# Two-layer decoder with latent attention, gated linear recurrence and product-key experts

A Trainium2 kernel in raw Bass, and a series of changes to it. Each change is traced through the code, then its result is given.

The kernel keeps 512 tokens of width 1024 on chip and streams weight tiles through a ring of four slots, where ACT makes a high part of each tile and the Pool engine or DVE makes the low part. The first layer is latent attention and the second a gated recurrence computed per head in eight levels; each is followed by a product-key expert layer, which runs three token tiles densely over all keys and the last tile by gathered rows. In the recurrence Pool takes differences of cumulated log gates into `diff`, ACT exponentiates them, DVE scales keys and queries into `xx`, PE multiplies, and DVE masks the result into `a_sb` for the `values` matmuls. Most large buffers are cuts of one arena, and PSUM banks are handed out by `Banks`, which records for each key the bank's earlier key. Ordering between engines comes from counted semaphores such as `level_x`, `level_exp`, `a_used` and the `freed` counts.

## The inputs

The reference program's inputs, by name, type and shape:

~~~text
x: float32 [1, 512, 1024]
positions: int32 [1, 512]
ln_mix: float32 [2, 1024]
ln_ffn: float32 [2, 1024]
ln_final: float32 [1024]
mla_w_in: float32 [1, 1024, 704]
mla_q_norm: float32 [1, 384]
mla_w_q_up: float32 [1, 384, 1536]
mla_kv_norm: float32 [1, 256]
mla_w_kv_up: float32 [1, 256, 2048]
mla_w_out: float32 [1, 1024, 1024]
hg_w_in: float32 [1, 1024, 4096]
hg_lb: float32 [2, 1024]
hg_out_norm: float32 [1, 1024]
hg_w_out: float32 [1, 1024, 1024]
peer_w_q: float32 [2, 1024, 2048]
peer_sub_keys: float32 [2, 8, 2, 128, 128]
peer_u: float32 [2, 16384, 1024]
peer_v: float32 [2, 16384, 1024]
~~~

## The kernel

This version passes the check below. Parts that the changes do not touch are left out, as marked.

~~~python
from contextlib import ExitStack
import numpy as np
import concourse.bass as bass
from concourse import mybir
ALU = mybir.AluOpType
ACT = mybir.ActivationFunctionType
AX = mybir.AxisListType
F32 = mybir.dt.float32
F32R = mybir.dt.float32r
BF16 = mybir.dt.bfloat16
F16 = mybir.dt.float16
I32 = mybir.dt.int32
U32 = mybir.dt.uint32
P = 128
SEQ, DM = 512, 1024
TT = SEQ // P
KC = DM // P
HEADS = 8
EPS = 1e-6
Q_LORA, KV_LORA, NOPE, ROPE = 384, 256, 128, 64
QC, VC = Q_LORA // P, KV_LORA // P
ATT_SCALE = float(NOPE + ROPE) ** -0.5
THETA = 10000.0
NKEYS, TOPK = 128, 16
HK = HEADS * TOPK
AHEAD = 3
LEVELS = 7
STAIRS = 8 * TOPK + 8
LOWEST = -3.0e38
SMALLEST_F = 2.0 ** -63
INV_2PI = 1.0 / (2.0 * np.pi)
ROUNDER = 12582912.0
TWO_PI = [6.28125, 0.0019350051879882812]
TWO_PI.append(2.0 * np.pi - TWO_PI[0] - TWO_PI[1])
PI_BELOW = 3.1415925
RING = 4
GF = 4
GG = NKEYS // GF
DENSE_T = TT - 1
D = DENSE_T * P
FAR = TT - 1
QUADS = D // 4
HALF_QUADS = 8
HALF_TOK = 4 * HALF_QUADS
HALVES = QUADS // HALF_QUADS
ROWS = 6
EARLY_ROWS = 4
FIRST_GATHER = 12
FIRST_DVE_LOW = 28
ROUTES_AT = 32
FIRST_QUAD, END_QUAD = 36, 116
STREAM = [("z", 7), ("q_up", 6), ("k_up", 2), ("v_up", 2), ("mla_out", 8),
          ("pq0", 16), ("u0", NKEYS), ("v0", NKEYS),
          ("hg_q", 8), ("hg_f", 8), ("hg_g", 8), ("hg_i", 8), ("hg_out", 8),
          ("pq1", 16), ("u1", NKEYS), ("v1", NKEYS)]
BASE, N_TILES = {}, 0
for _name, _n in STREAM:
    BASE[_name] = N_TILES
    N_TILES += _n
C_ID, C_ONE, C_IOTA, C_CAUSAL, C_INV, C_SGN, C_COLS = 0, 128, 256, 384, 512, 513, 514
G_NAMES = [("mix0", KC), ("ffn0", KC), ("mix1", KC), ("ffn1", KC), ("q", QC), ("kv", VC), ("out", KC),
           ("lb0", KC), ("lb1", KC)]
G_AT, G_COLS = {}, 0
# ... lines 64 to 66 left out
ARENA = 26272
M_LEVEL, M_IOTA, M_PAIR, M_COLS = SEQ, SEQ + 8 * P, SEQ + 9 * P, SEQ + 9 * P + 2 * TOPK
GATE_UNIT = 4096.0
def quads_before(tile):
    return QUADS * min(max(tile - FIRST_QUAD, 0), END_QUAD - FIRST_QUAD) // (END_QUAD - FIRST_QUAD)
def dots_before(tile):
    first = FIRST_DVE_LOW - RING + 1
    return HK * min(max(tile - first, 0), NKEYS - first) // (NKEYS - first)
def dots_done_by(count):
    return next(t for t in range(NKEYS) if dots_before(t + 1) >= count)
def low_by_dve(n):
    return any(BASE[f"u{k}"] + FIRST_DVE_LOW <= n < BASE[f"v{k}"] + NKEYS for k in range(2))
def lows_before(n):
    return sum(not low_by_dve(k) for k in range(n)), sum(low_by_dve(k) for k in range(n))
# ... lines 81 to 86 left out
    def add(self, key, frees, tile=None, banks=tuple(range(8))):
        n = self.turn.get(banks, 0)
        self.turn[banks] = n + 1
        bank = self.bank[key] = banks[n % len(banks)]
        self.before[key] = self.last.get(bank)
        self.last[bank] = key
        if tile is None:
            self.signals += 1
            self.ready[key] = ("ps_ready", self.signals)
        else:
            self.ready[key] = ("tile_used", tile + 1)
        self.count[frees] += 1
        self.frees[key] = (frees, self.count[frees])
def recurrence():
    for n in range(8 * HEADS + 2):
        h, p = divmod(n, 8)
        if n < 8 * HEADS:
            if p == 1:
                yield "kd", h, 0
            yield "a", h, p
            if p == 2:
                yield "st", h, 0
        if n >= 2:
            yield ("values", *divmod(n - 2, 8))
            if (n - 2) % 8 == 7:
                yield "ho", (n - 2) // 8, 0
        if n % 8 == 0 and n >= 16:
            yield "hss", n // 8 - 2, 0
    yield "hss", HEADS - 1, 0
def plan():
    b = Banks()
    def norm(k):
        for c in range(KC):
            b.add(("xT", k, c), "dve")
    def eight(name, last_tile, frees):
        for n in range(8):
            b.add((name, n), frees, last_tile if n == 7 else None)
# ... lines 124 to 156 left out
    for n in range(8):
        b.add(("hg_q", n), "act", BASE["hg_q"] + n)
    for n in range(8):
        b.add(("hg_f", n), "act", BASE["hg_f"] + n)
    for n in range(8):
        b.add(("hg_g", n), "act", BASE["hg_g"] + n)
    eight("hg_i", BASE["hg_i"] + 7, "act")
    for what, h, p in recurrence():
        if what == "a":
            b.add(("a", h, p), "dve", None, (0, 1, 2, 3))
        elif what != "values":
            b.add((what, h), *{"kd": ("kd", None, (4,)), "st": ("state", None, (5,)),
                               "ho": ("act", None, (6, 7)), "hss": ("sum", None, (5,))}[what])
    eight("hg_out", BASE["hg_out"] + 7, "dve")
    peer(1)
    return b
def model(nc, x, pos, consts, masks, gains, fgain, frows, mla_t, hg_t, pq_t, keys_t, u_t, u_rows, v_t, out):
    jobs = plan()
    ctx = ExitStack()
    with ctx:
        def sb(name, shape, dt=F32):
            return ctx.enter_context(nc.sbuf_tensor(name, shape, dt))
        sems = {}
        def sem(name):
            if name not in sems:
                sems[name] = ctx.enter_context(nc.semaphore(name))
            return sems[name]
        acts_dram = nc.dram_tensor("acts_dram", [NKEYS, P, D], F32, kind="Internal").ap()
        gates_dram = nc.dram_tensor("gates_dram", [GG, P, HALVES, GF, HALF_TOK], F32, kind="Internal").ap()
        PS = ctx.enter_context(nc.psum_tensor("PS", [P, 8, 512], F32))
# ... lines 187 to 207 left out
        level_mask = [mask[:, SEQ + P * n:SEQ + P * (n + 1)] for n in range(8)]
        def f32(ap):
            return ap.bitcast(F32)
        def cut(offset, *shape):
            n = int(np.prod(shape))
            ap = arena[:, offset:offset + n]
            if len(shape) == 1:
                return ap
            names = "abcd"[:len(shape)]
            return ap.rearrange(f"p ({' '.join(names)}) -> p {' '.join(names)}", **dict(zip(names, shape)))
# ... lines 218 to 249 left out
        routeT = cut(16032, 4 * D).bitcast(F16).rearrange("p (n t w) -> p n t w", n=4, w=2)
        onehot1 = cut(17568, 1024).bitcast(F16).rearrange("p (o t e) -> p o t e", o=2, t=8)
        same2 = cut(18592, 512).bitcast(F16).rearrange("p (t e) -> p t e", t=8)
        onehot2 = cut(19104, 2048).bitcast(F16).rearrange("p (o n t e) -> p o n t e", o=2, n=2, t=8)
        product = cut(17568, RING, D)
        far_gain = cut(17568, DM)
        far_x = cut(21152, DM)
        row = [cut(22176 + DM * n, DM) for n in range(EARLY_ROWS)]
        row += [cut(11264 + DM * n, DM) for n in range(ROWS - EARLY_ROWS)]
        gq, gk, gb, gg_, gv = (cut(4096 * n, HEADS, SEQ) for n in range(5))
        vrec = gv.rearrange("p a b -> p (a b)").rearrange("p (t d) -> p t d", t=TT)
        R0 = 20480
        e_all, diff, xx = cut(R0, 2, SEQ), cut(R0 + 1024, 2, SEQ), cut(R0 + 2048, 2, SEQ)
        kdec, kdT = cut(R0 + 3072, SEQ), cut(R0 + 3584, TT, P)
        a_sb = cut(R0 + 4096, 2, SEQ)
        state = cut(R0 + 5120, 3, P)
        lbt = cut(R0 + 5504, 4, KC)
        final_gain = cut(0, DM)
        final = cut(1024, TT, DM)
# ... lines 269 to 281 left out
        onehots = sem("onehots")
        def chunked(ap):
            return ap.rearrange("p (c t) -> p c t", t=P)
        def PSb(key):
            return PS[:, jobs.bank[key], :]
        def ready(eng, key):
            name, count = jobs.ready[key]
            eng.wait_ge(sem(name), count)
        def free(ins, key):
            return ins.then_inc(freed[jobs.frees[key][0]], 1)
        def was_freed(eng, key):
            frees, count = jobs.frees[key]
            eng.wait_ge(freed[frees], count)
        def wait_low(eng, n):
            by_pool, by_dve = lows_before(n)
            if low_by_dve(n):
                eng.wait_ge(dve_low, by_dve + 1)
            else:
                eng.wait_ge(pool_low, by_pool + 1)
        def row_landed(eng, layer, k):
            per_layer = len(range(k % ROWS, 2 * HK, ROWS))
            eng.wait_ge(row_in[k % ROWS], 16 * (per_layer * layer + k // ROWS + 1))
        def row_consumed(eng, layer, k):
            if k < HK:
                eng.wait_ge(sem("dotted"), HK * layer + k + 1)
            else:
                eng.wait_ge(sem("far_added"), HK * layer + k - HK + 1)
        def product_at(ap, c):
            r, col = (c % RING % 2) * 4, D if c % RING < 2 else 0
            return ap[:, r:r + DENSE_T, col:col + P]
        u_at, v_at = u_rows, v_t.rearrange("l c p d -> (l c p) d")
        blocks = {
            "z": mla_t, "pq0": pq_t[0], "u0": u_t[0], "v0": v_t[0], "hg_q": hg_t, "pq1": pq_t[1],
            "u1": u_t[1], "v1": v_t[1],
        }
        block = ctx.enter_context(nc.Block())
        @block.sync
        def _(sp):
            def load_tile(n, src, slot):
                if n >= RING:
                    wait_low(sp, n - RING)
                sp.dma_start(w_raw[:, slot, :], src).then_inc(landed[slot], 16)
            def load_range(name, count, first=0):
                tiles = blocks[name]
                for k in range(first, first + count):
                    load_tile(BASE[name] + k, tiles[k], (BASE[name] + k) % RING)
# ... lines 328 to 333 left out
            load_range("z", 23, 2)
            sp.dma_start(mask_bits[:, :], masks).then_inc(sem("mask_in"), 16)
            def experts(layer):
                u, v = blocks[f"u{layer}"], blocks[f"v{layer}"]
                bu, bv = BASE[f"u{layer}"], BASE[f"v{layer}"]
                load_range(f"pq{layer}", RING)
                was_freed(sp, ("mla_out", 7) if layer == 0 else ("hg_out", 7))
                sp.dma_start(keysT, keys_t[layer]).then_inc(sem("keys_in"), 16)
                sp.dma_start(far_gain, frows[layer:layer + 1, :].partition_broadcast(P))\
                    .then_inc(sem("far_gain_in"), 16)
                load_range(f"pq{layer}", 16 - RING, RING)
                def store_act(c):
                    sp.wait_ge(gelu_done, NKEYS * layer + 4 + c + 1)
                    sp.dma_start(acts_dram[c], act_st[:, c % RING, :]).then_inc(act_stored[c % RING], 16)
                def store_gates(h):
                    sp.wait_ge(gate_moved, 4 + QUADS * layer + HALF_QUADS * (h + 1))
                    sp.dma_start(
                        gates_dram[:, :, h].rearrange("g p f t -> p g (f t)"),
                        gate_st[:, h % 2].rearrange("p g f t -> p g (f t)")).then_inc(gate_stored[h % 2], 16)
                def load_act(c):
                    sp.wait_ge(act_stored[c % RING], 16 * (NKEYS // RING * layer + c // RING + 1))
                    if c >= RING:
                        sp.wait_ge(sem("product_made"), NKEYS * layer + c - RING + 1)
                    sp.dma_start(act_ld[:, c % RING, :], acts_dram[c]).then_inc(act_loaded[c % RING], 16)
                def load_gates(g):
                    if g >= 2:
                        sp.wait_ge(sem("product_made"), NKEYS * layer + GF * (g - 1))
                    sp.dma_start(gate_ld[:, g % 2].rearrange("p h f t -> p (h f t)"),
                                 gates_dram[g].rearrange("p h f t -> p (h f t)")).then_inc(gate_loaded[g % 2], 16)
                stored = 0
                for s in range(2 * NKEYS + 8):
                    if s < NKEYS:
                        load_tile(bu + s, u[s], (bu + s) % RING)
                    elif s < 2 * NKEYS:
                        load_tile(bv + s - NKEYS, v[s - NKEYS], (bv + s - NKEYS) % RING)
                    if 8 <= s < NKEYS + 8:
                        store_act(s - 8)
                    if stored < HALVES and quads_before(s - 8) >= HALF_QUADS * (stored + 1):
                        store_gates(stored)
                        stored += 1
                    if s == NKEYS - 1:
                        for b in range(2):
                            sp.wait_ge(gate_stored[b], 16 * (HALVES // 2) * (layer + 1))
                        load_gates(0)
                    c = s - NKEYS - 1
                    if 0 <= c < NKEYS:
                        if c % GF == 2 and c // GF + 1 < GG:
                            load_gates(c // GF + 1)
                        load_act(c)
# ... lines 383 to 392 left out
        def _(pool):
            def lows(first, end):
                for n in range(first, end):
                    pool.wait_ge(hi_ready, n + 1)
                    pool.tensor_tensor(w_lo[:, n % RING, :], w_raw[:, n % RING, :], f32(w_hi[:, n % RING, :]),
                                       ALU.subtract).then_inc(pool_low, 1)
            def gather(layer, first, end):
                for k in range(first, end):
                    if k >= ROWS:
                        row_consumed(pool, layer, k - ROWS)
                    elif layer:
                        row_consumed(pool, layer - 1, 2 * HK - 1)
                    at = row_at[:, k % HK:k % HK + 1]
                    pool.indirect_dma_start(row[k % ROWS], None, u_at if k < HK else v_at,
                                            bass.IndirectOffsetOnAxis(ap=at, axis=0))\
                        .then_inc(row_in[k % ROWS], 16)
            def gathers(layer):
                bu = BASE[f"u{layer}"]
                pool.wait_ge(sem("row_at"), layer + 1)
                pool.wait_ge(sem("far_scaled"), layer + 1)
                gather(layer, 0, EARLY_ROWS)
                lows(bu + FIRST_GATHER, bu + FIRST_DVE_LOW)
                pool.wait_ge(sem("routed"), layer + 1)
                gather(layer, EARLY_ROWS, 2 * HK)
            def take_diff(n):
                h, k = divmod(n, 8)
                if n >= 2:
                    if (n - 2) % 8 == 0:
                        pool.wait_ge(sem("k_decayed"), (n - 2) // 8 + 1)
                    else:
                        pool.wait_ge(sem("level_x"), (n - 2) // 8 * LEVELS + (n - 2) % 8)
                d = diff[:, n % 2, :]
                if k == 0:
                    b4 = chunked(gb[:, h, :])
                    ins = pool.tensor_tensor(chunked(d), b4[:, :, P - 1:P].broadcast_to([P, TT, P]), b4,
                                             ALU.subtract)
                else:
                    m = P >> k
                    bb = gb[:, h, :].rearrange("p (b m) -> p b m", m=2 * m)
                    ins = pool.tensor_tensor(d.rearrange("p (b m) -> p b m", m=2 * m), bb,
                                             bb[:, :, m - 1:m].broadcast_to([P, SEQ // (2 * m), 2 * m]),
                                             ALU.subtract)
                ins.then_inc(sem("level_diff"), 1)
            lows(0, BASE["u0"] + FIRST_GATHER)
            gathers(0)
            lows(BASE["hg_q"], BASE["hg_out"] + RING - 1)
            pool.wait_ge(sem("cumulated"), HEADS)
            for n in range(2):
                take_diff(n)
# ... lines 442 to 447 left out
        def _(act):
            step = [0]
            def chain(ins):
                step[0] += 1
                ins.then_inc(sem("act_step"), 1)
                act.wait_ge(sem("act_step"), step[0])
            def high(n, slot, lap):
# ... lines 455 to 458 left out
            def next_high(n):
                if n + RING < N_TILES:
                    high(n + RING, n % RING, (n + RING) // RING)
# ... lines 462 to 474 left out
            def norm(k, last_tile=None):
                rstd_of_resid(k)
                if k == 0:
                    for n in range(RING):
                        high(n, n, 0)
                    act.wait_ge(sem("gain_in"), 16)
                elif last_tile is not None:
                    next_high(last_tile)
                for c in range(KC):
                    g = G_AT[["mix0", "ffn0", "mix1", "ffn1"][k]] + c
                    ready(act, ("xT", k, c))
                    act.activation(x_hi[:, c, :], PSb(("xT", k, c)), ACT.Copy,
                                   scale=gain[:, g:g + 1]).then_inc(sem("x_high"), 1)
            norm(0)
            for n in range(2):
# ... lines 490 to 531 left out
            def head_high(h):
                ready(act, ("o", h))
                act.activation(x_hi[:, h, :], PSb(("o", h)), ACT.Copy).then_inc(sem("o_high"), 1)
# ... lines 535 to 551 left out
            def experts(layer):
# ... lines 553 to 571 left out
                def gelu(c):
                    act.wait_ge(tile_used, bu + c + 1)
                    if c >= RING:
                        act.wait_ge(act_stored[c % RING], 16 * (NKEYS // RING * layer + c // RING))
                    elif layer:
                        act.wait_ge(act_stored[c % RING], 16 * (NKEYS // RING * layer))
                    act.activation(act_st[:, c % RING, :], PS[:, c % 4, 0:D], ACT.Gelu).then_inc(gelu_done, 1)
                def move_gates(q):
                    h, k = q // HALF_QUADS, q % HALF_QUADS
# ... lines 581 to 583 left out
                    act.activation(
                        gate_st[:, h % 2].rearrange("p g f t -> p (g f) t")[:, :, 4 * k:4 * k + 4],
                        PS[:, 4 + q % 4, :].rearrange("p (t e) -> p e t", t=4),
                        ACT.Copy, scale=1.0 / GATE_UNIT).then_inc(gate_moved, 1)
                def far_gelu_of(b):
                    part = slice(b * HK // 4, (b + 1) * HK // 4)
                    act.wait_ge(sem("dotted"), HK * layer + (b + 1) * HK // 4)
                    act.activation(far_gelu[:, part], far_act[:, part], ACT.Gelu).then_inc(sem("far_gelu"), 1)
                def product_high(c):
                    act.wait_ge(sem("product_made"), NKEYS * layer + c + 1)
                    if c % RING >= 2:
                        act.wait_ge(tile_used, bu + NKEYS)
                    if c >= RING:
                        act.wait_ge(tile_used, bv + c - RING + 1)
# ... lines 598 to 600 left out
                for s in range(2 * NKEYS):
                    if s == ROUTES_AT - 4:
                        act.wait_ge(sem("top_less_max"), TT * (layer + 1))
                        act.activation(top, top, ACT.Exp).then_inc(sem("top_exp"), 1)
                    if s < NKEYS:
                        for q in range(quads_before(s), quads_before(s + 1)):
# ... lines 607 to 624 left out
            for n in range(8):
                ready(act, ("hg_g", n))
                free(act.activation(gg_[:, n, :], PSb(("hg_g", n)), ACT.Silu), ("hg_g", n))
                next_high(BASE["hg_g"] + n)
            act.wait_ge(sem("bound_less_max"), 1)
            act.activation(lbt[:, 0:2, :], lbt[:, 0:2, :], ACT.Exp).then_inc(sem("bound_exp"), 1)
            for h in range(HEADS):
                act.wait_ge(sem("forget"), h + 1)
                if h >= 2:
                    act.wait_ge(sem("cumulated"), h - 1)
                act.activation(diff[:, h % 2, :], gb[:, h, :], ACT.Ln).then_inc(sem("forget_log"), 1)
            for n in range(8):
                next_high(BASE["hg_i"] + n)
            for n in range(8):
                ready(act, ("hg_i", n))
                free(act.activation(vrec[:, n // 2, (n % 2) * 512:(n % 2) * 512 + 512],
                                    PSb(("hg_i", n)), ACT.Copy), ("hg_i", n))
            def head_out(h):
                ready(act, ("ho", h))
                free(act.activation(gq[:, h, :], PSb(("ho", h)), ACT.Copy), ("ho", h))
            for h in range(HEADS):
                act.wait_ge(sem("cumulated"), h + 1)
                if h >= 2:
                    was_freed(act, ("st", h - 2))
                    act.wait_ge(sem("q_decayed"), h - 1)
                act.activation(e_all[:, h % 2, :], gb[:, h, :], ACT.Exp).then_inc(sem("decay"), 1)
                for k in range(8):
                    n = 8 * h + k
                    act.wait_ge(sem("level_diff"), n + 1)
                    d = diff[:, n % 2, :]
                    if k == 0:
                        act.activation(d, d, ACT.Exp).then_inc(sem("level_exp"), 1)
                        continue
                    d4 = d.rearrange("p (b s m) -> p b s m", s=2, m=P >> k)
                    act.activation(d4[:, :, 0], d4[:, :, 0], ACT.Exp, scale=-1.0)
                    act.activation(d4[:, :, 1], d4[:, :, 1], ACT.Exp).then_inc(sem("level_exp"), 1)
                    if k == 2:
                        ready(act, ("kd", h))
                        free(act.activation(kdT.rearrange("p a b -> p (a b)"), PSb(("kd", h)), ACT.Copy),
                             ("kd", h))
                    if k == 3 and h >= 1:
                        head_out(h - 1)
            def head_root(h):
                was_freed(act, ("hss", h))
                act.activation(gk[:, h, :], gk[:, h, :], ACT.Sqrt).then_inc(sem("head_root"), 1)
            def gated_high(h):
                act.wait_ge(sem("gated"), h + 1)
                act.activation(x_hi[:, h, :], gq[:, h, :], ACT.Copy).then_inc(sem("gated_high"), 1)
            head_root(0)
            head_root(1)
# ... lines 675 to 686 left out
        def _(dve):
            step = [0]
            def chain(ins):
                step[0] += 1
                ins.then_inc(sem("dve_step"), 1)
                dve.wait_ge(sem("dve_step"), step[0])
            def wide(ap, shape, at):
                return ap.unsqueeze(at).broadcast_to(shape)
            def mean_square(k, t):
                dve.wait_ge(sem("squares"), TT * k + t + 1)
                dve.tensor_scalar(stat[:, 4 + t:5 + t], stat[:, t:t + 1], 1.0 / DM, EPS, ALU.mult, ALU.add)\
                   .then_inc(sem("mean"), 1)
            def reciprocal_root(k, t):
                dve.wait_ge(sem("root"), TT * k + t + 1)
                chain(dve.reciprocal(stat[:, t:t + 1], stat[:, 8 + t:9 + t]))
            def scale_rows(k, t):
                reciprocal_root(k, t)
                dve.tensor_scalar(scaled[:, t, :], resid[:, t, :], stat[:, t:t + 1], None, ALU.mult)\
                   .then_inc(sem("scaled"), 1)
            def norm(k, name=None, scale=scale_rows):
                for t in range(TT + 2):
                    if name is not None and t < TT:
                        add_to_resid(name, t)
                    if 1 <= t <= TT:
                        mean_square(k, t - 1)
                    if t >= 2:
                        scale(k, t - 2)
                if scale is not scale_rows:
                    return
                for c in range(KC):
                    g = G_AT[["mix0", "ffn0", "mix1", "ffn1"][k]] + c
                    dve.wait_ge(sem("x_high"), KC * k + c + 1)
                    free(dve.scalar_tensor_tensor(x_lo[:, c, :], PSb(("xT", k, c)), gain[:, g:g + 1],
                                                  f32(x_hi[:, c, :]), ALU.mult, ALU.subtract),
                         ("xT", k, c))
# ... lines 722 to 751 left out
            chain(dve.tensor_scalar(sinT, sinT, const[:, C_SGN:C_SGN + 1], None, ALU.mult))
            def rotate(dst, raw, swapped, key):
                if raw is not None:
                    chain(dve.tensor_tensor(dst, raw, cosT, ALU.mult))
# ... lines 756 to 822 left out
            free(dve.tensor_tensor(x_lo[:, h, :], PSb(("o", h)), f32(x_hi[:, h, :]), ALU.subtract), ("o", h))
            def sixteen(values, places, source, groups):
                for half in range(2):
                    part = slice(8 * half, 8 * half + 8)
# ... lines 827 to 868 left out
            def experts(layer):
# ... lines 870 to 887 left out
                def gates():
                    dve.wait_ge(sem("top_exp"), layer + 1)
                    flat = top.rearrange("p t h k -> p (t h) k")
                    chain(dve.tensor_reduce(gsum, flat, AX.X, ALU.add))
                    chain(dve.reciprocal(gsum, gsum))
                    dve.tensor_tensor(flat, flat, wide(gsum, [P, TT * HEADS, TOPK], 2), ALU.mult)\
                       .then_inc(sem("gates"), 1)
                def routes():
                    def twice(bank):
                        return wide(PS[:, bank, 0:D], [P, D, 2], 2)
# ... lines 898 to 905 left out
                def make_onehots(o):
# ... lines 907 to 910 left out
                    def slots(n):
                        return wide(routeT[:, n, 8 * o:8 * o + 8], full, 2)
                    def pairs(ap):
                        return ap.rearrange("p t (e w) -> p t e w", w=2)
                    if o or layer:
# ... lines 916 to 919 left out
                    dve.tensor_tensor(pairs(onehot2[:, o % 2, 1]), pairs(same2), slots(3), ALU.mult)\
                       .then_inc(onehots, 1)
                def low(n):
                    dve.wait_ge(hi_ready, n + 1)
                    dve.tensor_tensor(w_lo[:, n % RING, :], w_raw[:, n % RING, :], f32(w_hi[:, n % RING, :]),
                                      ALU.subtract).then_inc(dve_low, 1)
# ... lines 926 to 930 left out
                def far_weights(b):
                    part = slice(b * HK // 4, (b + 1) * HK // 4)
                    dve.wait_ge(sem("far_gelu"), 4 * layer + b + 1)
                    chain(dve.tensor_tensor(far_w[:, part], far_gelu[:, part],
                                            top[:, FAR].rearrange("p h k -> p (h k)")[:, part], ALU.mult))
                def far_add(k):
                    row_landed(dve, layer, HK + k)
                    r = row[(HK + k) % ROWS]
                    if k:
                        dve.wait_ge(sem("far_added"), HK * layer + k)
                    dve.scalar_tensor_tensor(resid[:, FAR, :], r, far_w[:, k:k + 1], resid[:, FAR, :],
                                             ALU.mult, ALU.add).then_inc(sem("far_added"), 1)
# ... lines 943 to 950 left out
                    dve.tensor_tensor(product[:, c % RING, :].rearrange(tokens, t=HALF_TOK),
                                      act_ld[:, c % RING, :].rearrange(tokens, t=HALF_TOK),
                                      gate_ld[:, g % 2, :, c % GF, :], ALU.mult).then_inc(sem("product_made"), 1)
                def product_low(c):
                    dve.wait_ge(sem("product_high"), NKEYS * layer + c + 1)
                    dve.tensor_tensor(product_at(x_lo, c), product[:, c % RING, :].rearrange("p (t n) -> p t n", n=P),
                                      product_at(f32(x_hi), c), ALU.subtract).then_inc(sem("product_low"), 1)
                octet = 0
                for s in range(FIRST_DVE_LOW - RING + 1, 2 * NKEYS):
                    if s + RING - 1 < 2 * NKEYS:
                        low(bu + s + RING - 1)
                    if s == ROUTES_AT - 4:
                        gates()
                    if s == ROUTES_AT + 1:
                        routes()
                    while octet < QUADS // 2 and 2 * octet < quads_before(s + 2):
                        make_onehots(octet)
                        octet += 1
                    if 0 <= s - (NKEYS - 2) < NKEYS:
                        product_low(s - (NKEYS - 2))
                    if 0 <= s - (NKEYS - 3) < NKEYS:
                        make_product(s - (NKEYS - 3))
                    for k in range(dots_before(s), dots_before(s + 1)):
                        far_dot(k)
                    for b in range(4):
                        if s == dots_done_by((b + 1) * HK // 4) + 3:
                            far_weights(b)
                    if s >= NKEYS:
                        far_add(s - NKEYS)
            experts(0)
            norm(2, "v0")
            dve.tensor_tensor(lbt[:, 2, :], gain[:, G_AT["lb0"]:G_AT["lb0"] + KC],
                              gain[:, G_AT["lb1"]:G_AT["lb1"] + KC], ALU.max).then_inc(sem("bound"), 1)
            dve.wait_ge(sem("bound"), 1)
            both = gain[:, G_AT["lb0"]:G_AT["lb0"] + 2 * KC].rearrange("p (s k) -> p s k", s=2)
            dve.tensor_tensor(lbt[:, 0:2, :], both, wide(lbt[:, 2, :], [P, 2, KC], 1), ALU.subtract)\
               .then_inc(sem("bound_less_max"), 1)
            dve.wait_ge(sem("bound_exp"), 1)
            chain(dve.tensor_tensor(lbt[:, 2, :], lbt[:, 0, :], lbt[:, 1, :], ALU.add))
# ... lines 990 to 994 left out
            for h in range(HEADS):
                was_freed(dve, ("hg_f", h))
                chain(dve.tensor_scalar(gb[:, h, :], gb[:, h, :], lbt[:, 3, h:h + 1], lbt[:, 1, h:h + 1],
                                        ALU.mult, ALU.add))
                chain(dve.tensor_scalar(gk[:, h, :], gb[:, h, :], -1.0, 1.0, ALU.mult, ALU.add))
                dve.tensor_scalar(gb[:, h, :], gb[:, h, :], SMALLEST_F, None, ALU.max)\
                   .then_inc(sem("forget"), 1)
            dve.wait_ge(sem("mask_in"), 16)
            for h in range(HEADS):
                dve.wait_ge(sem("forget_log"), h + 1)
                dve.tensor_tensor_scan(gb[:, h, :], keep, diff[:, h % 2, :], 0.0, ALU.mult, ALU.add)\
                   .then_inc(sem("cumulated"), 1)
            dve.wait_ge(sem("cumulated"), HEADS)
            def scale_level(n):
                h, k = divmod(n, 8)
                d = diff[:, n % 2, :]
                dve.wait_ge(sem("level_exp"), n + 1)
                if k == 0:
                    dve.tensor_tensor(kdec, gk[:, h, :], d, ALU.mult).then_inc(sem("k_decayed"), 1)
                    return
                x = h * LEVELS + k - 1
                if x >= 2:
                    ready(dve, ("a", (x - 2) // LEVELS, (x - 2) % LEVELS + 1))
                def halves(ap):
                    return ap.rearrange("p (b s m) -> p b s m", s=2, m=P >> k)
                for half, src in enumerate((gk, gq)):
                    ins = dve.tensor_tensor(halves(xx[:, x % 2, :])[:, :, half],
                                            halves(src[:, h, :])[:, :, half], halves(d)[:, :, half], ALU.mult)
                ins.then_inc(sem("level_x"), 1)
            def mask_level(n):
                h, p = divmod(n, 8)
                ready(dve, ("a", h, p))
                if n >= 2:
                    dve.wait_ge(sem("a_used"), n - 1)
                w = P // 2 if p else P
                free(dve.tensor_tensor(a_sb[:, n % 2, 0:TT * w].rearrange("p (c t) -> p c t", t=w),
                                       PSb(("a", h, p))[:, 0:TT * w].rearrange("p (c t) -> p c t", t=w),
                                       level_mask[(p - 1) % 8][:, 0:w].unsqueeze(1).broadcast_to([P, TT, w]),
                                       ALU.mult), ("a", h, p))
            def states(h):
                ready(dve, ("st", h))
                st = PSb(("st", h))
                if h >= 1:
                    ready(dve, ("ho", h - 1))
                chain(dve.tensor_copy(state[:, 0, :], st[:, 0:P]))
                for c in (1, 2):
                    ins = dve.scalar_tensor_tensor(state[:, c, :], state[:, c - 1, :],
                                                   e_all[:, h % 2, c * P + P - 1:c * P + P],
                                                   st[:, c * P:(c + 1) * P], ALU.mult, ALU.add)
                    chain(ins) if c == 1 else free(ins, ("st", h))
            def head_square(h):
                was_freed(dve, ("ho", h))
                dve.tensor_tensor(gk[:, h, :], gq[:, h, :], gq[:, h, :], ALU.mult).then_inc(sem("head_sq"), 1)
                dve.wait_ge(sem("head_sq"), h + 1)
                was_freed(dve, ("hg_g", h))
                g = G_AT["out"] + h
                chain(dve.scalar_tensor_tensor(gq[:, h, :], gq[:, h, :], gain[:, g:g + 1], gg_[:, h, :],
                                               ALU.mult, ALU.mult))
            def head_mean(h):
                ready(dve, ("hss", h))
                free(dve.tensor_scalar(gk[:, h, :], PSb(("hss", h)), 1.0 / P, EPS, ALU.mult, ALU.add),
                     ("hss", h))
            def gated_low(h):
                dve.wait_ge(sem("gated_high"), h + 1)
                dve.tensor_tensor(x_lo[:, h, :], gq[:, h, :], f32(x_hi[:, h, :]), ALU.subtract)\
                   .then_inc(sem("gated_low"), 1)
            for n in range(8 * HEADS):
# ... lines 1062 to 1072 left out
                if k == 7:
                    dve.wait_ge(sem("level_x"), (h + 1) * LEVELS)
                    dve.tensor_tensor(gq[:, h, :], gq[:, h, :], e_all[:, h % 2, :], ALU.mult)\
                       .then_inc(sem("q_decayed"), 1)
            mask_level(8 * HEADS - 2)
            mask_level(8 * HEADS - 1)
            for h in range(HEADS):
# ... lines 1080 to 1084 left out
                chain(dve.reciprocal(gk[:, h, :], gk[:, h, :]))
                dve.tensor_tensor(gq[:, h, :], gq[:, h, :], gk[:, h, :], ALU.mult).then_inc(sem("gated"), 1)
                if h >= 1:
                    gated_low(h - 1)
# ... lines 1089 to 1100 left out
        def _(pe):
            def begin(key):
                if jobs.before[key] is not None:
                    was_freed(pe, jobs.before[key])
            def end(mm, key):
                mm.then_inc(sem(jobs.ready[key][0]), 1)
# ... lines 1107 to 1143 left out
            def norm(k):
                for t in range(TT):
                    pe.wait_ge(sem("scaled"), TT * k + t + 1)
                    for c in range(KC):
                        if t == 0:
                            begin(("xT", k, c))
                        mm = pe.transpose(PSb(("xT", k, c))[:, t * P:(t + 1) * P],
                                          scaled[:, t, c * P:(c + 1) * P], ident)
                        if t == TT - 1:
                            end(mm, ("xT", k, c))
# ... lines 1154 to 1214 left out
            def experts(layer):
# ... lines 1216 to 1252 left out
                for c in range(NKEYS):
                    if c == ROUTES_AT:
                        route_rows()
                    for q in range(quads_before(c), quads_before(c + 1)):
                        spread(q)
                    wait_low(pe, bu + c)
                    pe.wait_ge(gelu_done, NKEYS * layer + c + 1)
                    across(PS[:, c % 4, 0:D], (bu + c) % RING).then_inc(tile_used, 1)
                pe.wait_ge(gate_moved, QUADS * (layer + 1) + 4)
                for c in range(NKEYS):
# ... lines 1263 to 1282 left out
            was_freed(pe, ("hg_i", 7))
            def upper(ap, p):
                return ap.rearrange("p (b s m) -> p b s m", s=2, m=P >> p)[:, :, 1]
            for what, h, p in recurrence():
                if what == "kd":
                    begin(("kd", h))
                    pe.wait_ge(sem("k_decayed"), h + 1)
                    for c in range(TT):
                        mm = pe.transpose(PSb(("kd", h))[:, c * P:(c + 1) * P], kdec[:, c * P:(c + 1) * P],
                                          ident)
                    end(mm, ("kd", h))
                elif what == "a":
                    begin(("a", h, p))
                    x = h * LEVELS + p - 1
                    if p:
                        pe.wait_ge(sem("level_x"), x + 1)
                    for c in range(TT):
                        t = slice(c * P, (c + 1) * P)
                        if p:
                            both = xx[:, x % 2, t]
                            mm = pe.matmul(PSb(("a", h, p))[:, c * P // 2:(c + 1) * P // 2], both,
                                           upper(both, p), start=True, stop=True)
                        else:
                            mm = pe.matmul(PSb(("a", h, p))[:, t], gk[:, h, t], gq[:, h, t], start=True,
                                           stop=True)
                    end(mm, ("a", h, p))
                elif what == "st":
                    begin(("st", h))
                    was_freed(pe, ("kd", h))
                    for c in range(TT - 1):
                        mm = pe.matmul(PSb(("st", h))[:, c * P:(c + 1) * P], kdT[:, c, :],
                                       vrec[:, c, h * P:(h + 1) * P], start=True, stop=True)
                    end(mm, ("st", h))
                elif what == "hss":
                    begin(("hss", h))
                    pe.wait_ge(sem("head_sq"), h + 1)
                    end(pe.matmul(PSb(("hss", h)), ones, gk[:, h, :], start=True, stop=True), ("hss", h))
                elif what == "values":
                    if p == 0:
                        begin(("ho", h))
                    was_freed(pe, ("a", h, p))
                    for c in range(TT):
                        w = P // 2 if p else P
                        dst = PSb(("ho", h))[:, c * P:(c + 1) * P]
                        mm = pe.matmul(upper(dst, p) if p else dst, vrec[:, c, h * P:(h + 1) * P],
                                       a_sb[:, (8 * h + p) % 2, c * w:(c + 1) * w],
                                       start=p == 0 and c == 0, stop=False, skip_group_check=True)
                    mm.then_inc(sem("a_used"), 1)
                else:
                    was_freed(pe, ("st", h))
                    pe.wait_ge(sem("q_decayed"), h + 1)
                    for c in range(1, TT):
                        t = slice(c * P, (c + 1) * P)
                        mm = pe.matmul(PSb(("ho", h))[:, t], state[:, c - 1, :], gq[:, h, t], start=False,
                                       stop=c == TT - 1, skip_group_check=True)
                    end(mm, ("ho", h))
            token_major("hg_out", 8, 0, lambda kc: pe.wait_ge(sem("gated_low"), kc + 1))
            experts(1)
def _constants():
# ... lines 1342 to 1344 left out
    c[:, C_IOTA:C_IOTA + P] = np.arange(P)
    c[:, C_CAUSAL:C_CAUSAL + P] = np.where(np.arange(P)[None, :] <= np.arange(P)[:, None], 0.0, -1e30)
    row = np.arange(P) % ROPE
    inv = np.float32(THETA) ** (-np.arange(0, ROPE, 2, dtype=np.float32) / np.float32(ROPE))
# ... lines 1349 to 1361 left out
def _across_tiles(w):
    n = w.shape[1]
    return w.reshape(KC, P, n // P, P).transpose(2, 1, 0, 3).reshape(n // P, P, KC * P)
def _block_tiles(w):
    k, n = w.shape
    b = w.reshape(k // P, P, n // P, P).transpose(2, 0, 1, 3).reshape(-1, 8, P, P)
    return b.transpose(0, 2, 1, 3).reshape(-1, P, 8 * P)
def _columns(g):
    return g.reshape(-1, P).T
def kernel(**inputs):
# ... lines 1372 to 1406 left out
    args = [nc.dram_tensor(k, v.shape, _mybir.dt.from_np(v.dtype), kind="ExternalInput").ap()
            for k, v in arrays.items()]
    args.append(nc.dram_tensor("out_0", (SEQ, DM), _mybir.dt.float32, kind="ExternalOutput").ap())
# ... lines 1410 to 1413 left out
~~~

## The check

Each version is built for the chip and then run in the instruction-level simulator with its race detector on. The run must end, and the outputs must be finite and agree with the reference within bounds. A version can fail by a data race (a PSUM bank conflict among them), a semaphore race, a deadlock, NaN or inf, wrong values, a read of memory that it has not written, or a refusal by the build. The simulator fills memory that was never written with NaN and refuses most reads of bytes that still belong to an earlier tile.

## Change 1, to the kernel above

This one passes the check and is taken as given; a later change starts from it.

~~~diff
--- before.py
+++ after.py
@@ -46,9 +46,9 @@
 ROWS = 6
 EARLY_ROWS = 4
 FIRST_GATHER = 12
-FIRST_DVE_LOW = 28
-ROUTES_AT = 32
-FIRST_QUAD, END_QUAD = 36, 116
+FIRST_DVE_LOW = 36
+ROUTES_AT = 38
+FIRST_QUAD, END_QUAD = 41, 118
 STREAM = [("z", 7), ("q_up", 6), ("k_up", 2), ("v_up", 2), ("mla_out", 8),
           ("pq0", 16), ("u0", NKEYS), ("v0", NKEYS),
           ("hg_q", 8), ("hg_f", 8), ("hg_g", 8), ("hg_i", 8), ("hg_out", 8),
@@ -957,8 +957,6 @@
                                       product_at(f32(x_hi), c), ALU.subtract).then_inc(sem("product_low"), 1)
                 octet = 0
                 for s in range(FIRST_DVE_LOW - RING + 1, 2 * NKEYS):
-                    if s + RING - 1 < 2 * NKEYS:
-                        low(bu + s + RING - 1)
                     if s == ROUTES_AT - 4:
                         gates()
                     if s == ROUTES_AT + 1:
@@ -977,6 +975,8 @@
                             far_weights(b)
                     if s >= NKEYS:
                         far_add(s - NKEYS)
+                    if s + RING - 1 < 2 * NKEYS:
+                        low(bu + s + RING - 1)
             experts(0)
             norm(2, "v0")
             dve.tensor_tensor(lbt[:, 2, :], gain[:, G_AT["lb0"]:G_AT["lb0"] + KC],
~~~

## Change 2, to the kernel above

This one passes the check and is taken as given; a later change starts from it.

~~~diff
--- before.py
+++ after.py
@@ -256,7 +256,11 @@
         far_x = cut(21152, DM)
         row = [cut(22176 + DM * n, DM) for n in range(EARLY_ROWS)]
         row += [cut(11264 + DM * n, DM) for n in range(ROWS - EARLY_ROWS)]
-        gq, gk, gb, gg_, gv = (cut(4096 * n, HEADS, SEQ) for n in range(5))
+        gk, gq, gb, gg_, gv = (cut(4096 * n, HEADS, SEQ) for n in range(5))
+        def keys_and_queries(h, m):
+            both = arena[:, h * SEQ:h * SEQ + SEQ]
+            return bass.AP(both.tensor, both.offset,
+                           [list(both.ap[0]), [2 * m, SEQ // (2 * m)], [HEADS * SEQ + m, 2], [1, m]])
         vrec = gv.rearrange("p a b -> p (a b)").rearrange("p (t d) -> p t d", t=TT)
         R0 = 20480
         e_all, diff, xx = cut(R0, 2, SEQ), cut(R0 + 1024, 2, SEQ), cut(R0 + 2048, 2, SEQ)
~~~

## Change 3, on top of change 2

~~~diff
--- before.py
+++ after.py
@@ -106,10 +106,9 @@
             yield "a", h, p
             if p == 2:
                 yield "st", h, 0
-        if n >= 2:
-            yield ("values", *divmod(n - 2, 8))
-            if (n - 2) % 8 == 7:
-                yield "ho", (n - 2) // 8, 0
+        if n >= 2 and (n - 2) % 8 == 7:
+            yield "values", (n - 2) // 8, 0
+            yield "ho", (n - 2) // 8, 0
         if n % 8 == 0 and n >= 16:
             yield "hss", n // 8 - 2, 0
     yield "hss", HEADS - 1, 0
@@ -1021,20 +1020,26 @@
                     ready(dve, ("a", (x - 2) // LEVELS, (x - 2) % LEVELS + 1))
                 def halves(ap):
                     return ap.rearrange("p (b s m) -> p b s m", s=2, m=P >> k)
-                for half, src in enumerate((gk, gq)):
-                    ins = dve.tensor_tensor(halves(xx[:, x % 2, :])[:, :, half],
-                                            halves(src[:, h, :])[:, :, half], halves(d)[:, :, half], ALU.mult)
-                ins.then_inc(sem("level_x"), 1)
+                dve.tensor_tensor(halves(xx[:, x % 2, :]), keys_and_queries(h, P >> k), halves(d), ALU.mult)\
+                   .then_inc(sem("level_x"), 1)
             def mask_level(n):
                 h, p = divmod(n, 8)
                 ready(dve, ("a", h, p))
-                if n >= 2:
-                    dve.wait_ge(sem("a_used"), n - 1)
-                w = P // 2 if p else P
-                free(dve.tensor_tensor(a_sb[:, n % 2, 0:TT * w].rearrange("p (c t) -> p c t", t=w),
-                                       PSb(("a", h, p))[:, 0:TT * w].rearrange("p (c t) -> p c t", t=w),
-                                       level_mask[(p - 1) % 8][:, 0:w].unsqueeze(1).broadcast_to([P, TT, w]),
-                                       ALU.mult), ("a", h, p))
+                if p == 0:
+                    if h >= 2:
+                        dve.wait_ge(sem("a_used"), h - 1)
+                    free(dve.tensor_tensor(chunked(a_sb[:, h % 2, :]), chunked(PSb(("a", h, p))),
+                                           level_mask[LEVELS].unsqueeze(1).broadcast_to([P, TT, P]), ALU.mult),
+                         ("a", h, p))
+                    return
+                was_freed(dve, ("a", h, p - 1))
+                m, half = P >> p, P // 2
+                blocks = half // m
+                kept = a_sb[:, h % 2, :].rearrange("p (c b s m) -> p c b s m", c=TT, s=2, m=m)[:, :, :, 1]
+                given = PSb(("a", h, p))[:, 0:TT * half].rearrange("p (c b m) -> p c b m", c=TT, m=m)
+                where = mask_bits[:, M_LEVEL + P * (p - 1):M_LEVEL + P * (p - 1) + half]
+                where = where.rearrange("p (b m) -> p b m", m=m).unsqueeze(1).broadcast_to([P, TT, blocks, m])
+                free(dve.copy_predicated(kept, where, given), ("a", h, p))
             def states(h):
                 ready(dve, ("st", h))
                 st = PSb(("st", h))
@@ -1322,15 +1327,12 @@
                     pe.wait_ge(sem("head_sq"), h + 1)
                     end(pe.matmul(PSb(("hss", h)), ones, gk[:, h, :], start=True, stop=True), ("hss", h))
                 elif what == "values":
-                    if p == 0:
-                        begin(("ho", h))
-                    was_freed(pe, ("a", h, p))
+                    begin(("ho", h))
+                    was_freed(pe, ("a", h, LEVELS))
                     for c in range(TT):
-                        w = P // 2 if p else P
-                        dst = PSb(("ho", h))[:, c * P:(c + 1) * P]
-                        mm = pe.matmul(upper(dst, p) if p else dst, vrec[:, c, h * P:(h + 1) * P],
-                                       a_sb[:, (8 * h + p) % 2, c * w:(c + 1) * w],
-                                       start=p == 0 and c == 0, stop=False, skip_group_check=True)
+                        t = slice(c * P, (c + 1) * P)
+                        mm = pe.matmul(PSb(("ho", h))[:, t], vrec[:, c, h * P:(h + 1) * P], a_sb[:, h % 2, t],
+                                       start=c == 0, stop=False, skip_group_check=True)
                     mm.then_inc(sem("a_used"), 1)
                 else:
                     was_freed(pe, ("st", h))
~~~

The change scales keys and queries in one tensor_tensor, merges a head's levels in a_sb with copy_predicated, and issues one values step per head. Two things are to be checked: whether kept, where and given name the same positions at each level, so that a_sb ends as the sum of masked levels, and whether a_used, counted per head, keeps a_sb[:, h % 2] unchanged until values has read it.

At level p PE multiplies by `upper(both, p)`, so each chunk c yields 64 columns ordered (b, m) with m = P >> p, and `given` reads 256 columns as (c, b, m). `kept` splits each 128-token chunk into (b, s, m) and takes s = 1, the same upper tokens in the same order. `where` takes the 64 mask columns of level p - 1, as the old multiply did, repeated over c. The p == 0 multiply writes all 512 columns first. A key in a lower half and a token in the upper half of one 2m block meet at a single m, so the levels fill different positions. `was_freed(dve, ("a", h, p - 1))` puts each write after the one before, so `a_sb` ends as the sum.

`values` raises `a_used` once per head, after waiting on `("a", h, LEVELS)`. At p == 0 with h >= 2, DVE waits for h - 1, which means `values` of head h - 2, the last reader of `a_sb[:, h % 2]`, is done. PE issues that step at n = 8h - 7, before `("a", h, 0)`, so the wait is met.

Verdict: it passes the check.

Result: the version passed the check.

## Change 4, on top of change 3

~~~diff
--- before.py
+++ after.py
@@ -46,9 +46,9 @@
 ROWS = 6
 EARLY_ROWS = 4
 FIRST_GATHER = 12
-FIRST_DVE_LOW = 28
-ROUTES_AT = 32
-FIRST_QUAD, END_QUAD = 36, 116
+FIRST_DVE_LOW = 36
+ROUTES_AT = 38
+FIRST_QUAD, END_QUAD = 41, 118
 STREAM = [("z", 7), ("q_up", 6), ("k_up", 2), ("v_up", 2), ("mla_out", 8),
           ("pq0", 16), ("u0", NKEYS), ("v0", NKEYS),
           ("hg_q", 8), ("hg_f", 8), ("hg_g", 8), ("hg_i", 8), ("hg_out", 8),
@@ -162,7 +162,7 @@
     eight("hg_i", BASE["hg_i"] + 7, "act")
     for what, h, p in recurrence():
         if what == "a":
-            b.add(("a", h, p), "dve", None, (0, 1, 2, 3))
+            b.add(("a", h, p), "dve", None, (0, 1))
         elif what != "values":
             b.add((what, h), *{"kd": ("kd", None, (4,)), "st": ("state", None, (5,)),
                                "ho": ("act", None, (6, 7)), "hss": ("sum", None, (5,))}[what])
@@ -309,6 +309,13 @@
                 eng.wait_ge(sem("dotted"), HK * layer + k + 1)
             else:
                 eng.wait_ge(sem("far_added"), HK * layer + k - HK + 1)
+        def scaling(n):
+            return PS[:, 2 + n % 2, :]
+        def scaling_used(eng, n):
+            if n >= 0 and n % 8 == 0:
+                eng.wait_ge(sem("k_decayed"), n // 8 + 1)
+            elif n >= 0:
+                eng.wait_ge(sem("level_x"), n // 8 * LEVELS + n % 8)
         def product_at(ap, c):
             r, col = (c % RING % 2) * 4, D if c % RING < 2 else 0
             return ap[:, r:r + DENSE_T, col:col + P]
@@ -420,10 +427,7 @@
             def take_diff(n):
                 h, k = divmod(n, 8)
                 if n >= 2:
-                    if (n - 2) % 8 == 0:
-                        pool.wait_ge(sem("k_decayed"), (n - 2) // 8 + 1)
-                    else:
-                        pool.wait_ge(sem("level_x"), (n - 2) // 8 * LEVELS + (n - 2) % 8)
+                    pool.wait_ge(sem("level_exp"), n - 1)
                 d = diff[:, n % 2, :]
                 if k == 0:
                     b4 = chunked(gb[:, h, :])
@@ -654,13 +658,16 @@
                 for k in range(8):
                     n = 8 * h + k
                     act.wait_ge(sem("level_diff"), n + 1)
+                    scaling_used(act, n - 2)
                     d = diff[:, n % 2, :]
                     if k == 0:
-                        act.activation(d, d, ACT.Exp).then_inc(sem("level_exp"), 1)
+                        act.activation(scaling(n), d, ACT.Exp).then_inc(sem("level_exp"), 1)
                         continue
-                    d4 = d.rearrange("p (b s m) -> p b s m", s=2, m=P >> k)
-                    act.activation(d4[:, :, 0], d4[:, :, 0], ACT.Exp, scale=-1.0)
-                    act.activation(d4[:, :, 1], d4[:, :, 1], ACT.Exp).then_inc(sem("level_exp"), 1)
+                    def halves(ap):
+                        return ap.rearrange("p (b s m) -> p b s m", s=2, m=P >> k)
+                    act.activation(halves(scaling(n))[:, :, 0], halves(d)[:, :, 0], ACT.Exp, scale=-1.0)
+                    act.activation(halves(scaling(n))[:, :, 1], halves(d)[:, :, 1], ACT.Exp)\
+                       .then_inc(sem("level_exp"), 1)
                     if k == 2:
                         ready(act, ("kd", h))
                         free(act.activation(kdT.rearrange("p a b -> p (a b)"), PSb(("kd", h)), ACT.Copy),
@@ -960,8 +967,6 @@
                                       product_at(f32(x_hi), c), ALU.subtract).then_inc(sem("product_low"), 1)
                 octet = 0
                 for s in range(FIRST_DVE_LOW - RING + 1, 2 * NKEYS):
-                    if s + RING - 1 < 2 * NKEYS:
-                        low(bu + s + RING - 1)
                     if s == ROUTES_AT - 4:
                         gates()
                     if s == ROUTES_AT + 1:
@@ -980,6 +985,8 @@
                             far_weights(b)
                     if s >= NKEYS:
                         far_add(s - NKEYS)
+                    if s + RING - 1 < 2 * NKEYS:
+                        low(bu + s + RING - 1)
             experts(0)
             norm(2, "v0")
             dve.tensor_tensor(lbt[:, 2, :], gain[:, G_AT["lb0"]:G_AT["lb0"] + KC],
@@ -1010,7 +1017,7 @@
             dve.wait_ge(sem("cumulated"), HEADS)
             def scale_level(n):
                 h, k = divmod(n, 8)
-                d = diff[:, n % 2, :]
+                d = scaling(n)
                 dve.wait_ge(sem("level_exp"), n + 1)
                 if k == 0:
                     dve.tensor_tensor(kdec, gk[:, h, :], d, ALU.mult).then_inc(sem("k_decayed"), 1)
~~~

The change makes ACT write its exponentials to PS banks 2 and 3, confines the "a" keys to banks 0 and 1, and moves low and its constants later. Two things are to be checked: whether the first writes to scaling(n) are ordered after the hg_i copies have finished reading those banks, and whether level_exp at n - 1 means that diff[:, n % 2] is free for take_diff(n).

`eight("hg_i", BASE["hg_i"] + 7, "act")` adds eight keys on the default tuple of eight banks, and `add` hands banks out in rotation, so one `hg_i` copy reads bank 2 and another bank 3. ACT makes these copies into `vrec`. `scaling(0)` is bank 2. Before writing it ACT waits for `cumulated` and for `level_diff` at 1; `scaling_used(act, -2)` emits nothing. `cumulated` follows the Ln activations, which ACT issues before the copies, and Pool's first `level_diff` follows `cumulated`. None of these waits implies that a copy is done: `was_freed(pe, ("hg_i", 7))` holds only PE. The Trainium skill's page "ScalarE: Activation LUTs" says back-to-back ACTIVATEs overlap, so issue order alone does not end the copy's read.

The Exp of step n - 2 raises `level_exp` to n - 1, and `scale_level` now reads `scaling(n)`, so in the level steps ACT is the only reader of `diff[:, n % 2]` and this place holds.

The first place breaks: the Exp of n = 0 writes bank 2 unordered after ACT's own `hg_i` read there. Bank 3 has the same gap at n = 1, met later.

Verdict: it fails with a data race.

Result: the version failed with a data race.

~~~text
RaceCondition: Single-core race (core 0)
WRITE(PS) without proper synchronization with prior op READ(PS) which is Activation instruction #915, but this WRITE is only synchronized with Activation instructions through #912.
Prior Instruction I-7807 : ACT Activation wait:S[ps_ready]>=155 out=[dt.float32@arena_set+16896:[[26272, 128], [1, 512]]] in=[dt.float32@PS_set+1024:[[4096, 128], [1, 512]], 0, 1, 0] func=ActivationFunctionType.Copy  update:S[act_freed]++1
Current Instruction I-7823 : ACT Activation wait:S[level_diff]>=1 out=[dt.float32@PS_set+1024:[[4096, 128], [1, 512]]] in=[dt.float32@arena_set+21504:[[26272, 128], [1, 512]], 0, 1, 0] func=ActivationFunctionType.Exp  update:S[level_exp]++1
~~~

## Change 5, on top of change 3

~~~diff
--- before.py
+++ after.py
@@ -1031,8 +1031,8 @@
                     free(dve.tensor_tensor(chunked(a_sb[:, h % 2, :]), chunked(PSb(("a", h, p))),
                                            level_mask[LEVELS].unsqueeze(1).broadcast_to([P, TT, P]), ALU.mult),
                          ("a", h, p))
+                    was_freed(dve, ("a", h, p))
                     return
-                was_freed(dve, ("a", h, p - 1))
                 m, half = P >> p, P // 2
                 blocks = half // m
                 kept = a_sb[:, h % 2, :].rearrange("p (c b s m) -> p c b s m", c=TT, s=2, m=m)[:, :, :, 1]
~~~

The change drops the was_freed wait before each copy_predicated of mask_level and puts one wait after the p == 0 multiply instead. Two things are to be checked: whether successive copy_predicated writes are ordered wherever their kept patterns overlap in a_sb, and whether the wait of values on ("a", h, LEVELS) implies that all eight writes of the head to a_sb have landed.

At p = 1, m is 64 and `kept` names columns 64 to 127 of each 128-column chunk of `a_sb[:, h % 2, :]`. At p = 2, m is 32 and it names columns 32 to 63 and 96 to 127, so both patterns hold columns 96 to 127. After the change, `mask_level` for p = 2 waits only on `ready(dve, ("a", h, 2))`. PE raises that after `level_x`, which `scale_level` increments, and after `begin`, which with four banks asks for the "a" key four steps back, or in head 0 at p = 2 for an `hg_i` key. Neither asks for the p = 1 copy. The Trainium skill's page "VectorE: DVE Perf Modes" says DRAIN is no data-visibility fence, so queue order does not stand in for a wait.

Each of a head's eight writes carries one `free`, and `values` waits for the count of `("a", h, LEVELS)`, the eighth, so PE does read after all eight.

That leaves the first place. The wait after the p == 0 multiply orders p = 1 behind it, but in head 0 the p = 2 copy writes columns that the p = 1 copy wrote, with no wait on that copy between them: a race on the arena.

Verdict: it fails with a data race.

Result: the version failed with a data race.

~~~text
RaceCondition: Single-core race (core 0)
WRITE(arena) without proper synchronization with prior op WRITE(arena) which is DVE instruction #1858, but this WRITE is only synchronized with DVE instructions through #1856.
Prior Instruction I-13694 : DVE CopyPredicated wait:S[ps_ready]>=163 out=[dt.float32@arena_set+24640:[[26272, 128], [128, 4], [1, 64]]] in=[dt.uint16@mask_bits_set+512:[[1696, 128], [0, 4], [1, 64]], dt.float32@PS_set+512:[[4096, 128], [1, 256]]]  update:S[dve_freed]++1
Current Instruction I-13699 : DVE CopyPredicated wait:S[ps_ready]>=164 out=[dt.float32@arena_set+24608:[[26272, 128], [64, 8], [1, 32]]] in=[dt.uint16@mask_bits_set+640:[[1696, 128], [0, 4], [1, 64]], dt.float32@PS_set+1024:[[4096, 128], [1, 256]]]  update:S[dve_freed]++1
Prior Instruction Traceback:
  File 
~~~

## Change 6, on top of change 3

~~~diff
--- before.py
+++ after.py
@@ -1020,8 +1020,10 @@
                     ready(dve, ("a", (x - 2) // LEVELS, (x - 2) % LEVELS + 1))
                 def halves(ap):
                     return ap.rearrange("p (b s m) -> p b s m", s=2, m=P >> k)
-                dve.tensor_tensor(halves(xx[:, x % 2, :]), keys_and_queries(h, P >> k), halves(d), ALU.mult)\
-                   .then_inc(sem("level_x"), 1)
+                for half, src in enumerate((gk, gq)):
+                    ins = dve.tensor_tensor(halves(xx[:, x % 2, :])[:, :, half],
+                                            halves(src[:, h, :])[:, :, half], halves(d)[:, :, half], ALU.mult)
+                ins.then_inc(sem("level_x"), 1)
             def mask_level(n):
                 h, p = divmod(n, 8)
                 ready(dve, ("a", h, p))
~~~

The change replaces the single tensor_tensor over keys_and_queries in scale_level with two, one from gk and one from gq, and leaves the merged a_sb path in place. Two things are to be checked: whether level_x, raised by the second instruction alone, also covers the first one's write to xx and read of diff, and whether the two fill xx exactly as keys_and_queries did.

For each k >= 1 the loop issues the `gk` instruction on half 0, then the `gq` instruction on half 1, and `ins` is the second. `level_x` therefore still rises once per level, seven times per head, as PE's `x + 1` and the count in `take_diff` expect. The Trainium skill's page "PSUM — Partial Sum Buffer" calls the VectorE queue strict FIFO and lets an attached increment fire on completion. The first instruction passes through that queue directly ahead, so the increment stands for its write to `xx` and its read of `diff` too. For x >= 2, `ready(dve, ("a", (x - 2) // LEVELS, (x - 2) % LEVELS + 1))` precedes both, so neither overwrites `xx` under PE.

`keys_and_queries(h, m)` started at `h * SEQ` in `gk`, stepped 2m over the blocks, and moved HEADS * SEQ + m = 4096 + m for s = 1. It thus named lower halves of `gk` and upper halves of `gq`. `halves(src[:, h, :])[:, :, half]` names `gk` at half 0 and `gq` at half 1. Each instruction fills 256 columns of `xx`, disjoint and 512 together, with the matching half of `d`.

Verdict: it passes the check.

Result: the version passed the check.

## Change 7, on top of change 1

~~~diff
--- before.py
+++ after.py
@@ -106,10 +106,9 @@
             yield "a", h, p
             if p == 2:
                 yield "st", h, 0
-        if n >= 2:
-            yield ("values", *divmod(n - 2, 8))
-            if (n - 2) % 8 == 7:
-                yield "ho", (n - 2) // 8, 0
+        if n >= 2 and (n - 2) % 8 == 7:
+            yield "values", (n - 2) // 8, 0
+            yield "ho", (n - 2) // 8, 0
         if n % 8 == 0 and n >= 16:
             yield "hss", n // 8 - 2, 0
     yield "hss", HEADS - 1, 0
@@ -163,7 +162,7 @@
     eight("hg_i", BASE["hg_i"] + 7, "act")
     for what, h, p in recurrence():
         if what == "a":
-            b.add(("a", h, p), "dve", None, (0, 1, 2, 3))
+            b.add(("a", h, p), "dve", None, (0, 1))
         elif what != "values":
             b.add((what, h), *{"kd": ("kd", None, (4,)), "st": ("state", None, (5,)),
                                "ho": ("act", None, (6, 7)), "hss": ("sum", None, (5,))}[what])
@@ -957,6 +956,8 @@
                                       product_at(f32(x_hi), c), ALU.subtract).then_inc(sem("product_low"), 1)
                 octet = 0
                 for s in range(FIRST_DVE_LOW - RING + 1, 2 * NKEYS):
+                    if s + RING - 1 < 2 * NKEYS:
+                        low(bu + s + RING - 1)
                     if s == ROUTES_AT - 4:
                         gates()
                     if s == ROUTES_AT + 1:
@@ -975,8 +976,6 @@
                             far_weights(b)
                     if s >= NKEYS:
                         far_add(s - NKEYS)
-                    if s + RING - 1 < 2 * NKEYS:
-                        low(bu + s + RING - 1)
             experts(0)
             norm(2, "v0")
             dve.tensor_tensor(lbt[:, 2, :], gain[:, G_AT["lb0"]:G_AT["lb0"] + KC],
~~~

The change yields one values step per head from recurrence, confines the "a" keys to banks 0 and 1, and moves low back to the start of each DVE step. Two things are to be checked: whether a_used can reach the n - 1 that mask_level(n) waits for, and whether the values matmuls that remain add all eight levels of a head into ("ho", h).

`recurrence` now yields `values` only where `(n - 2) % 8 == 7`, for head 0 at n = 9, behind every key from `("a", 0, 0)` to `("a", 1, 1)`. PE's `mm.then_inc(sem("a_used"), 1)` runs once per yield, 8 times in all. DVE's `mask_level(n)` keeps `dve.wait_ge(sem("a_used"), n - 1)` for n >= 2, so `mask_level(2)` needs 1 while the count is 0. The `free` of `("a", 0, 2)` is attached to the multiply behind that wait. The "a" keys alternate between banks 0 and 1, so `begin(("a", 0, 4))` waits for `("a", 0, 2)` to be freed. PE stops there, short of its first `values`, and DVE stops at `mask_level(2)`: each holds what the other needs.

The remaining `values` step has p = 0. It waits on `("a", h, 0)` and reads slot 0 of `a_sb` once, so the eight levels of a head cannot all reach `("ho", h)`. That would give wrong sums, but no `values` matmul is ever issued, so the deadlock is met first.

Verdict: it deadlocks.

Result: the version deadlocked.

~~~text
DeadlockException: Deadlock detected!
simulate(): machine quiescent with 30 timeline(s) still parked — deadlock:
  core 0 I-13719: parked on SemWait { wait: SyncWait { sync_type: semaphore, id: 201, ant_name: Some("a_used"), wait_mode: sem_ge_imm, wait_value: Some(1), wait_reg: None }, receive_overhead_ns: 7 }
  core 0 I-13721: parked on DeviceAcquire { device: Engine { engine: DVE, component: WAIT_STAGE }, role: OTHER, parts: DeviceParts { mask: 65535, mode: 0 } }
  core 0 I-1458: parked on SemWait { wait: SyncWait { sync_type: semaphore, id: 109, ant_name: Some("pool_low"), wait_mode: sem_ge_imm, wait_value: Some(114), wait_reg: None }, receive_overhead_ns: 0 }
[cut]
~~~

## Change 8, on top of change 3

~~~diff
--- before.py
+++ after.py
@@ -162,7 +162,7 @@
     eight("hg_i", BASE["hg_i"] + 7, "act")
     for what, h, p in recurrence():
         if what == "a":
-            b.add(("a", h, p), "dve", None, (0, 1, 2, 3))
+            b.add(("a", h, p), "dve", None, (0, 1))
         elif what != "values":
             b.add((what, h), *{"kd": ("kd", None, (4,)), "st": ("state", None, (5,)),
                                "ho": ("act", None, (6, 7)), "hss": ("sum", None, (5,))}[what])
@@ -309,6 +309,13 @@
                 eng.wait_ge(sem("dotted"), HK * layer + k + 1)
             else:
                 eng.wait_ge(sem("far_added"), HK * layer + k - HK + 1)
+        def scaling(n):
+            return PS[:, 2 + n % 2, :]
+        def scaling_used(eng, n):
+            if n >= 0 and n % 8 == 0:
+                eng.wait_ge(sem("k_decayed"), n // 8 + 1)
+            elif n >= 0:
+                eng.wait_ge(sem("level_x"), n // 8 * LEVELS + n % 8)
         def product_at(ap, c):
             r, col = (c % RING % 2) * 4, D if c % RING < 2 else 0
             return ap[:, r:r + DENSE_T, col:col + P]
@@ -420,10 +427,7 @@
             def take_diff(n):
                 h, k = divmod(n, 8)
                 if n >= 2:
-                    if (n - 2) % 8 == 0:
-                        pool.wait_ge(sem("k_decayed"), (n - 2) // 8 + 1)
-                    else:
-                        pool.wait_ge(sem("level_x"), (n - 2) // 8 * LEVELS + (n - 2) % 8)
+                    pool.wait_ge(sem("level_exp"), n - 1)
                 d = diff[:, n % 2, :]
                 if k == 0:
                     b4 = chunked(gb[:, h, :])
@@ -645,6 +649,7 @@
             def head_out(h):
                 ready(act, ("ho", h))
                 free(act.activation(gq[:, h, :], PSb(("ho", h)), ACT.Copy), ("ho", h))
+            was_freed(act, ("hg_i", 7))
             for h in range(HEADS):
                 act.wait_ge(sem("cumulated"), h + 1)
                 if h >= 2:
@@ -654,13 +659,16 @@
                 for k in range(8):
                     n = 8 * h + k
                     act.wait_ge(sem("level_diff"), n + 1)
+                    scaling_used(act, n - 2)
                     d = diff[:, n % 2, :]
                     if k == 0:
-                        act.activation(d, d, ACT.Exp).then_inc(sem("level_exp"), 1)
+                        act.activation(scaling(n), d, ACT.Exp).then_inc(sem("level_exp"), 1)
                         continue
-                    d4 = d.rearrange("p (b s m) -> p b s m", s=2, m=P >> k)
-                    act.activation(d4[:, :, 0], d4[:, :, 0], ACT.Exp, scale=-1.0)
-                    act.activation(d4[:, :, 1], d4[:, :, 1], ACT.Exp).then_inc(sem("level_exp"), 1)
+                    def halves(ap):
+                        return ap.rearrange("p (b s m) -> p b s m", s=2, m=P >> k)
+                    act.activation(halves(scaling(n))[:, :, 0], halves(d)[:, :, 0], ACT.Exp, scale=-1.0)
+                    act.activation(halves(scaling(n))[:, :, 1], halves(d)[:, :, 1], ACT.Exp)\
+                       .then_inc(sem("level_exp"), 1)
                     if k == 2:
                         ready(act, ("kd", h))
                         free(act.activation(kdT.rearrange("p a b -> p (a b)"), PSb(("kd", h)), ACT.Copy),
@@ -960,8 +968,6 @@
                                       product_at(f32(x_hi), c), ALU.subtract).then_inc(sem("product_low"), 1)
                 octet = 0
                 for s in range(FIRST_DVE_LOW - RING + 1, 2 * NKEYS):
-                    if s + RING - 1 < 2 * NKEYS:
-                        low(bu + s + RING - 1)
                     if s == ROUTES_AT - 4:
                         gates()
                     if s == ROUTES_AT + 1:
@@ -980,6 +986,8 @@
                             far_weights(b)
                     if s >= NKEYS:
                         far_add(s - NKEYS)
+                    if s + RING - 1 < 2 * NKEYS:
+                        low(bu + s + RING - 1)
             experts(0)
             norm(2, "v0")
             dve.tensor_tensor(lbt[:, 2, :], gain[:, G_AT["lb0"]:G_AT["lb0"] + KC],
@@ -1010,7 +1018,7 @@
             dve.wait_ge(sem("cumulated"), HEADS)
             def scale_level(n):
                 h, k = divmod(n, 8)
-                d = diff[:, n % 2, :]
+                d = scaling(n)
                 dve.wait_ge(sem("level_exp"), n + 1)
                 if k == 0:
                     dve.tensor_tensor(kdec, gk[:, h, :], d, ALU.mult).then_inc(sem("k_decayed"), 1)
~~~

The change makes ACT write its exponentials to PS banks 2 and 3 after a wait on hg_i, confines "a" to banks 0 and 1, and moves low later in the step. Two things are to be checked: whether was_freed(act, ("hg_i", 7)) and scaling_used order every write to scaling(n) after earlier accesses of its bank, and whether level_exp at n - 1 means that diff[:, n % 2] is free for take_diff(n).

The eight `hg_i` keys take one bank each, and ACT frees them all. `was_freed(act, ("hg_i", 7))` stands ahead of the head loop, so ACT waits for its own eighth copy before `scaling(0)` and `scaling(1)`. In the recurrence "a" uses banks 0 and 1 and the other keys 4 to 7, so banks 2 and 3 hold only `scaling`. From n = 2, `scaling_used(act, n - 2)` waits for `k_decayed` at (n - 2) // 8 + 1, or for `level_x` at 7 per head plus the level. Those are the counts that `scale_level(n - 2)` raises on reading that bank, so each write is ordered. `hg_out` takes these banks again only after PE has waited for `level_x` at 56 for `("a", 7, 7)`, which the last read of `scaling` raises.

The Exp of step n - 2 brings `level_exp` to n - 1, and `scale_level` reads `scaling(n)`, leaving ACT the only reader of `diff[:, n % 2]` in the level steps. Two Exps on ACT's strict FIFO share the second's increment, so the slot is free.

As for `low`, `make_product(c)` runs at s = c + 125 with lows through bu + c + 127 made, while SP's `load_act(c)` sits behind a wait for bu + c + 125.

Verdict: it passes the check.

Result: the version passed the check.
